# A change to a kernel

A Trainium2 kernel in raw Bass. Each change is traced through the code before it is run; then its result is given, and at the end why.

## The inputs

From the reference program:

~~~python
D_MODEL = 1024
BATCH = 1
SEQ = 256
DEPTH = 2
D_A = D_MODEL // 2
HEAD_A = 64
N_HEADS_A = D_A // HEAD_A
LORA_DECAY = 64
LORA_ICLR = 64
LORA_GATE = 128
N_DIR = 2
C_RWKV = 3 * D_A + N_DIR * LORA_DECAY + N_DIR * LORA_ICLR + LORA_GATE
RWKV_SPLITS = [D_A, 2 * D_A, 3 * D_A, 3 * D_A + N_DIR * LORA_DECAY,
               3 * D_A + N_DIR * LORA_DECAY + N_DIR * LORA_ICLR]
DECAY_SCALE = math.exp(-0.5)
GN_EPS = 64e-5
HEAD_B = 64
D_B = D_MODEL // 2
N_HEADS_B = D_B // (2 * HEAD_B)
C_ATTN = 3 * D_B
ALIBI_MAX_EXP = 8.0
Q_BLOCK = 128
N_BRANCH = 2
C_IN = C_RWKV + C_ATTN + N_BRANCH * D_MODEL
D_FF = ((8 * D_MODEL // 3 + 127) // 128) * 128
NORM_EPS = 1e-6
GRID_W = 64
CTX_LEN = 256
N_EVEN = (DEPTH + 1) // 2
N_ODD = DEPTH // 2
HEAD_DIM = 64
ATTN_HEADS = 8
KV_HEADS = 2
GQA_GROUP = ATTN_HEADS // KV_HEADS
WINDOW = 128
ATTN_BLOCK = 128
ROPE_BASE = 10000.0
GMLP_GROUPS = 8
GMLP_DIM = 64
CHUNK = 128
Q_W = ATTN_HEADS * HEAD_DIM
KV_W = KV_HEADS * HEAD_DIM
def setup_inputs(seed=0):
    out = dict(first_inputs(seed))
    for name, value in second_inputs(seed + 1).items():
        if name != "x":
            out[name + "_2"] = value
    return out
def setup_inputs(seed=0):
    import zlib
    import numpy as np
    out = dict(_drawn_inputs(seed))
    spreads = {}
    factors = {'norm_ffn1': 3.026,
     'k_k': 5.515,
     'ln_x_g': 5.241,
     'ln_x_b': 4.5,
     'q_gain': 4.32,
     'k_gain': 4.563,
     'subln_g': 3.882,
     'norm_ffn2': 3.954,
     'ctx_2': 3.808,
     'norm1_g_2': 6.81,
     'norm2_g_2': 35.608,
     'attn_sink_2': 8.0,
     'gmlp_b_s_2': 32.531,
     'pool_scale_2': 30.259}
    for name, (base, spread) in spreads.items():
        noise = np.random.default_rng([zlib.crc32(name.encode()), seed]).standard_normal(out[name].shape)
        drawn = base * np.exp(spread * noise) if base else spread * noise
        out[name] = __import__('jax').numpy.asarray(drawn.astype(out[name].dtype))
    for name, factor in factors.items():
        out[name] = (out[name] * factor).astype(out[name].dtype)
    return out
~~~

## The kernel

This version passes the check below. Parts that the changes do not touch are left out, as marked.

~~~python
import math
from contextlib import ExitStack
import numpy as np
import concourse.bass as bass
from concourse import mybir
F32 = mybir.dt.float32
F32R = mybir.dt.float32r
U32 = mybir.dt.uint32
ALU = mybir.AluOpType
ACT = mybir.ActivationFunctionType
AX = mybir.AxisListType
P = 128
D = 1024
SEQ = 256
NT = SEQ // P
KC = D // P
DEPTH = 2
BANK = 512
DA = D // 2
HA = 64
NHA = DA // HA
# ... lines 22 to 24 left out
C_IN = C_RWKV + C_ATTN + 2 * D
# ... lines 26 to 29 left out
EPS = 1e-6
# ... lines 31 to 33 left out
QW, KVW, AW = 512, 128, 512
# ... lines 35 to 37 left out
PH, NK, TOPK = 8, 128, 16
SLOTS = PH * TOPK
FAR = -1e30
RING = 10
DIAGS = 4
# ... lines 43 to 48 stand in the diff
    parts = {}
    i = np.arange(P)
# ... lines 51 to 57 left out
    before = [row < col, row > col]
# ... lines 59 to 90 left out
def pool_table():
    t = np.arange(SEQ)
    pool = []
    for w in POOL_WINDOWS:
        lo, hi = np.clip(t - w // 2, 0, SEQ), np.clip(t + w // 2, 0, SEQ)
# ... lines 96 to 99 left out
    def __init__(self, nc, eng, vector):
        self.nc, self.eng, self.on_vector = nc, eng, vector
# ... lines 102 to 104 left out
    def tt(self, out, a, b, op, free=False):
        self._order(free)
        return self.nc.vector.tensor_tensor(out, a, b, op)
    def mul(self, out, a, b, free=False):
        return self.tt(out, a, b, ALU.mult, free)
    def add(self, out, a, b, free=False):
        return self.tt(out, a, b, ALU.add, free)
    def sub(self, out, a, b, free=False):
        return self.tt(out, a, b, ALU.subtract, free)
    def ts(self, out, a, s1, op0, s2=None, op1=None, free=False):
        self._order(free)
        if op1 is None:
            return self.nc.vector.tensor_scalar(out, a, s1, None, op0)
        return self.nc.vector.tensor_scalar(out, a, s1, s2, op0, op1)
    def stt(self, out, a, s, b, op0, op1, free=False):
        self._order(free)
        return self.nc.vector.scalar_tensor_tensor(out=out, in0=a, scalar=s, in1=b, op0=op0, op1=op1)
    def dot(self, out, a, b, total, free=False):
# ... lines 123 to 125 left out
    def sum(self, out, a, free=False):
        self._order(free)
        return self.nc.vector.reduce_sum(out, a, AX.X)
    def max(self, out, a, free=False):
        self._order(free)
        return self.nc.vector.reduce_max(out, a, AX.X)
    def copy(self, out, a, free=False):
        self._order(free)
        if self.on_vector:
            return self.nc.vector.tensor_copy(out, a)
        return self.nc.scalar.copy(out, a)
    def recip(self, out, a, free=False):
        self._order(free)
        return self.nc.vector.reciprocal(out, a)
    def fn(self, out, a, func, scale=1.0, bias=0.0, total=None, free=False):
        self._order(free)
        kw = {} if total is None else {"accum_out": total}
        return self.nc.scalar.activation(out, a, func, bias=bias, scale=scale, **kw)
class Semaphores:
    def __init__(self, nc, ctx, names):
        self.sets = [{name: ctx.enter_context(nc.semaphore(f"{name}_{half}")) for name in names} for half in range(2)]
        self.now = 0
# ... lines 148 to 153 left out
class Kernel:
    def __init__(self, nc, ctx, sems):
        self.nc, self.ctx = nc, ctx
        self.sem, self.names = Semaphores(nc, ctx, sems), 0
        self.rows = [ctx.enter_context(nc.semaphore(f"row{r}")) for r in range(RING)]
# ... lines 159 to 165 left out
        self.X = self.sb("residual", [P, NT, D])
# ... lines 167 to 170 left out
        self.squares = self.sb("square_sums", [P, NT, 2])
        self.junk = self.sb("squares_out", [P, BANK])
        self.raw = self.sb("raw_weights", [P, 2, TILE])
        self.ps = ctx.enter_context(nc.psum_tensor("banks", [P, 8, BANK], F32))
# ... lines 175 to 182 left out
    def const(self, name):
        at, n, shape = self.place[name]
        a = self.C[:, at:at + n]
        if len(shape) == 1:
            return a
        names = "abc"[:len(shape)]
        return a.rearrange(f"p ({' '.join(names)}) -> p {' '.join(names)}", **dict(zip(names, shape)))
    def bank(self, b, *dims):
        a = self.ps[:, b, :]
        if dims:
            n = int(np.prod(dims))
            names = "abc"[:len(dims)]
            a = a[:, 0:n].rearrange(f"p ({' '.join(names)}) -> p {' '.join(names)}", **dict(zip(names, dims)))
        return a
    def clear(self):
        self.nc.gpsimd.sem_clear(self.sem.span())
        self.sem.now = 1 - self.sem.now
# ... lines 200 to 207 left out
    S = k.sem
# ... lines 209 to 237 left out
    turned, copied_v, copied_s = k.sem["turned"], k.sem["copied_v"], k.sem["copied_s"]
    ident = k.const("ident")
# ... lines 240 to 271 left out
def norm_stage(k, x, gain, out, scale_row=None, shift_row=None, ahead=None, turned_to=None, extra=()):
    nc = k.nc
    loaded, squared, rooted = k.sem["loaded"], k.sem["squared"], k.sem["rooted"]
    group = lambda to, n: to[:, n % 2 * 4:n % 2 * 4 + 4, n // 2 * P:n // 2 * P + P]
    reduced = k.sem["reduced"]
    with ExitStack() as c:
        g = k.sb("gain", [P, D], ctx=c)
        junk = k.sb("junk", [P, D], ctx=c)
        ss = k.sb("square_sums", [P, NT], ctx=c)
        rs = k.sb("root", [P, NT], ctx=c)
# ... lines 282 to 300 left out
                        act.wait_ge(k.sem["turned"], n + 1)
                        o.copy(group(turned_to.hi, n), k.bank(n, 4, P), free=True).then_inc(k.sem["copied_s"], 1)
# ... lines 303 to 307 left out
                        pe.wait_ge(k.sem["stored"], n // 2 + 1)
# ... lines 309 to 312 left out
                        last.then_inc(k.sem["turned"], 1)
# ... lines 314 to 328 left out
                    last.then_inc(k.sem["stored"], 1)
                if turned_to is not None:
                    for n in range(2 * NT):
                        dve.wait_ge(k.sem["copied_s"], n + 1)
# ... lines 333 to 345 left out
    def __init__(self, hi, lo):
        self.hi, self.lo = hi, lo
    def __getitem__(self, at):
        return Split(self.hi[at], self.lo[at])
    def rearrange(self, *a, **kw):
        return Split(self.hi.rearrange(*a, **kw), self.lo.rearrange(*a, **kw))
def split_sb(k, name, shape, ctx, at=(0, 0)):
    both = []
# ... lines 354 to 359 left out
        k.nc.tensor.matmul(k.bank(bank), k.const("ident"), k.C[:, 0:BANK], start=True, stop=True)
def multiply(nc, out, lhs, rhs, start, stop):
    nc.tensor.matmul(out, lhs.hi, rhs.hi, start=start, stop=False)
    nc.tensor.matmul(out, lhs.hi, rhs.lo, start=False, stop=False)
    return nc.tensor.matmul(out, lhs.lo, rhs.hi, start=False, stop=stop)
def turn_split_stage(k, jobs, beside=None):
    nc = k.nc
    turned, high, low = k.sem["turned"], k.sem["copied_s"], k.sem["copied_v"]
# ... lines 368 to 374 left out
                    last = nc.tensor.transpose(k.bank(n % 8)[:, c * P:c * P + P], src, k.const("ident"))
# ... lines 376 to 393 left out
    def __init__(self, tiles, pieces, depth=2, start=0):
        self.tiles, self.pieces, self.depth, self.start = tiles, pieces, depth, start
# ... lines 396 to 399 left out
    def raw(self, k, t, u):
        room = k.raw[:, :, :].rearrange("p a n -> p (a n)")
        n = 2 * TILE // self.depth
        return room[:, self.place(t, u) * n:(self.place(t, u) + 1) * n]
# ... lines 404 to 415 left out
    def ready(self, before):
        return sorted((max([t for t in range(before.tiles) if set(before.quarters(t)) & set(self.quarters(n))], default=-1), n)
                      for n in range(min(self.depth, self.tiles)))
# ... lines 419 to 424 left out
def row_weights(w, tiles, width, kc=KC, **places):
# ... lines 426 to 428 left out
    def __init__(self, w, cols, start=0):
        super().__init__(cols // 256, None, start=start)
        self.view, self.cols = w.rearrange("(k p) n -> p k n", p=P), cols
# ... lines 432 to 453 left out
class SideSums:
    BOTH = ((1, 7), (1, 4))
    HALF = KC // 2
    BLOCKS = ([(0, 4), (0, 0), (0, 5), (0, 6), (0, 7), (0, 8), (0, 9), (0, 1), (0, 10), (0, 11), (1, 10), (1, 11)],
              [(1, 0), (0, 2), (1, 1), (1, 2), (0, 3), (1, 3), (1, 4), (1, 5), (1, 6), (1, 7), (1, 8), (1, 9)])
    def __init__(self, k, tiles, bias, sums, ctx_sums, both, which, room):
        self.k, self.tiles, self.biases, self.sums, self.ctx_sums, self.which = k, tiles, bias, sums, ctx_sums, which
        self.both = both
        self.w, self.acc = room
# ... lines 463 to 492 left out
    def make(self, o, i):
# ... lines 494 to 499 left out
        for kc_ in range(self.HALF):
            o.eng.drain()
            w = self.w[:, i % 2, kc_ * BANK:(kc_ + 1) * BANK]
            for who in range(2 if n // 2 in self.both else 1):
                at = who * KC + n % 2 * self.HALF + kc_
                acc, c = self.acc[:, u, who], k.cond[:, at:at + 1]
# ... lines 506 to 511 stand in the diff
        for i in range(2):
            c = 2 * n + i
            yield (c, self.k.bank(4 + n)[:, i * P:(i + 1) * P], self.hT.hi[:, c, j * P:(j + 1) * P],
                   self.hT.lo[:, c, j * P:(j + 1) * P])
    def act(self, act, o, cast_piece):
        act.wait_ge(self.k.sem["reduced"], 1)
        o.fn(self.rs[:, :], self.rs[:, :], ACT.Sqrt).then_inc(self.k.sem["rooted"], 1)
        for n in range(PIECES):
            cast_piece(n)
            self.act_copies(act, o, 0, n)
        for n in range(KC // 2):
            self.act_copies(act, o, 1, n)
    def act_copies(self, act, o, j, n):
        act.wait_ge(self.k.sem["turned"], j * KC // 2 + n + 1)
        for c, bank, hi, _ in self.chunks(j, n):
            last = o.fn(hi, bank, ACT.Copy, scale=self.gain(c), free=True)
        last.then_inc(self.k.sem["copied_s"], 1)
    def dve(self, dve, o, low_piece):
        k, rs = self.k, self.rs
        o.add(rs[:, :], k.squares[:, :, 0], k.squares[:, :, 1])
        o.ts(rs[:, :], rs[:, :], 1.0 / D, ALU.mult, EPS, ALU.add).then_inc(k.sem["reduced"], 1)
        dve.wait_ge(k.sem["rooted"], 1)
        o.recip(rs[:, :], rs[:, :])
        self.dve_scale(o, 0, False)
        for n in range(PIECES):
            low_piece(n)
            self.dve_lows(dve, o, 0, n)
            if n == 0:
# ... lines 540 to 545 stand in the diff
        dve.wait_ge(self.k.sem["copied_s"], j * KC // 2 + n + 1)
        for c, bank, hi, lo in self.chunks(j, n):
            last = o.stt(lo, bank, self.gain(c), hi.bitcast(F32), ALU.mult, ALU.subtract, free=True)
        last.then_inc(self.k.sem["copied_v"], 1)
    def turn(self, pe, j):
        k = self.k
        if j == 0:
            keep_warm(k, 0, 2)
        pe.wait_ge(k.sem["stored"], j + 1)
        for n in range(KC // 2):
            if j:
                pe.wait_ge(k.sem["copied_v"], n + 1)
            for c, bank, _, _ in self.chunks(j, n):
                last = k.nc.tensor.transpose(bank, self.xn[:, j, c * P:(c + 1) * P], k.const("ident"))
            last.then_inc(k.sem["turned"], 1)
# ... lines 561 to 566 stand in the diff
        self.shift = lambda c: columns[:, 0, c:c + 1]
    def whole(self, n):
        return self.k.junk[:, n % 2 * 2 * P:(n % 2 + 1) * 2 * P].rearrange("p (c t) -> p c t", t=P)
    def act_copies(self, act, o, j, n):
        at = j * KC // 2 + n
        act.wait_ge(self.k.sem["turned"], at + 1)
        if at >= 2:
            act.wait_ge(self.k.sem["copied_v"], at - 1)
        for c, bank, _, _ in self.chunks(j, n):
            last = o.fn(self.whole(n)[:, c % 2, :], bank, ACT.Identity, scale=self.gain(c), bias=self.shift(c), free=True)
        last.then_inc(self.k.sem["copied_s"], 1)
    def dve_lows(self, dve, o, j, n):
        dve.wait_ge(self.k.sem["copied_s"], j * KC // 2 + n + 1)
        hi, lo = (x[:, 2 * n:2 * n + 2, j * P:(j + 1) * P] for x in (self.hT.hi, self.hT.lo))
        o.copy(hi, self.whole(n), free=True)
        o.sub(lo, self.whole(n), hi.bitcast(F32)).then_inc(self.k.sem["copied_v"], 1)
# ... lines 583 to 589 left out
def stream(k, block, wts, ahead, size, parts, done, done_per, finish_steps, act_steps=None, side=None, head=None, act_end=None,
           extra=()):
    nc = k.nc
    high, low = k.sem["high"], k.sem["low"]
    tiles, per = wts.tiles, wts.per_tile()
    base = [f * 1 for f in k.fills]
# ... lines 596 to 604 stand in the diff
        for t in range(first, min(depth, tiles)):
            wts.load(k, sp, t, t % 2)
        for last, n in early:
            if last < 0:
                ahead.load(k, sp, n, n % 2)
# ... lines 610 to 616 stand in the diff
        else:
            side.load(sp, 0)
            side.load(sp, 1)
            for t in range(depth, tiles):
                load(t, t % 2, t // 2)
                if t > depth:
# ... lines 623 to 629 stand in the diff
        if extra:
            sp.wait_ge(k.sem["written"], 16 * len(extra))
    @block.scalar
    def _(act):
        def part(t, u, m):
            sem = wts.sem(t, u)
            raw = wts.raw(k, t, u)
            act.wait_ge(k.arrived[sem], (m if depth == 2 else t // depth) * per + (base[sem] + per))
# ... lines 638 to 642 left out
        def first_piece(n):
            raw, cs = wts.raw(k, 0, 0), pieces(0)[n]
# ... lines 645 to 652 left out
        if head is not None:
            head.act(act, o, first_piece)
        else:
# ... lines 656 to 661 stand in the diff
        if act_end is not None:
            act_end(act, o)
    @block.vector
    def _(dve):
        o = Ops(nc, dve, True)
        def part(t, u, m):
            raw = wts.raw(k, t, u)
            for n, cs in enumerate(pieces(t)):
                early = isinstance(t, int) and t == 1 and n < PIECES - 1
# ... lines 671 to 677 stand in the diff
            raw, cs = wts.raw(k, 0, 0), pieces(0)[n]
            dve.wait_ge(high, n + 1)
            nc.vector.tensor_tensor(parts.lo[:, 0, cs], raw[:, cs], parts.hi[:, 0, cs].bitcast(F32), ALU.subtract).then_inc(low, 1)
        if head is not None:
            head.dve(dve, o, first_piece)
        else:
# ... lines 684 to 689 stand in the diff
                both(1, 1, 0)
            wts.each(dve, 2, tiles, both)
# ... lines 692 to 694 left out
                side.make(o, t - 1)
        finish_steps(dve, o, tiles - 1, (tiles - 1) % 2)
# ... lines 697 to 712 stand in the diff
def linear_stage(k, lhs, wts, width, finish, ahead=None, groups=NT, head=None, extra=(), act_end=None):
# ... lines 714 to 725 stand in the diff
                    if head is not None and isinstance(t, int) and t == 0:
                        head.turn(pe, j)
                    for kc_ in range(KC):
# ... lines 729 to 735 stand in the diff
                tile(t, t, 0)
            steps(pe, 2, wts.tiles, tile)
        def finish_steps(dve, o, t, u):
            for j in range(groups):
                dve.wait_ge(summed, t * groups + (j + 1))
                finish(o, t, j, k.bank(u * groups + j)[:, 0:width]).then_inc(drained, 1)
        stream(k, block, wts, ahead, size, parts, summed, groups, finish_steps, head=head, extra=extra, act_end=act_end)
    k.clear()
def linear_sum_stage(k, lhsT, kc, wts, finish, ahead=None, side=None, squares=False, extra=()):
# ... lines 745 to 747 left out
    with ExitStack() as c, nc.Block() as block:
        parts = split_sb(k, "weight_parts", [P, 2, step * D], c)
# ... lines 750 to 762 left out
                        last.then_inc(k.sem["summed"], 1)
# ... lines 764 to 768 left out
                    dve.wait_ge(k.sem["summed"], b + 1)
                    last = finish(o, b // 2, b % 2, k.bank(b))
                    if squares:
                        last.then_inc(k.sem["stored"], 1)
        stream(k, block, wts, ahead, step * D, parts, used, 1, finish_steps, side=side,
               act_end=(lambda act, o: square_pieces(k, act, o, k.sem["stored"])) if squares else None, extra=extra)
    k.clear()
class ContextKV:
    def __init__(self, k, a):
        self.k, self.a = k, a
        quarters = k.raw[:, 1, :].rearrange("p (q n) -> p q n", q=2)
        self.xT = quarters[:, 0].rearrange("p (c t) -> p c t", t=SEQ)
        self.w = quarters[:, 1].rearrange("p (c n) -> p c n", n=2 * KVW)
        self.shift = k.junk[:, 0:2 * KVW]
        self.root = k.squares[:, :, 0]
        self.kv = None
# ... lines 785 to 791 left out
        self.sums = k.sb("modulation_sums", [P, 2, 2 * D], ctx=c)
        self.wide = self.sums[:, 0, 0:D].rearrange("p (c t) -> p c t", t=P)
    def sp(self, sp):
        a, S = self.a, self.k.sem
# ... lines 796 to 822 left out
    def dve_columns(self, dve, o):
# ... lines 824 to 827 left out
        o.copy(folded, made, free=True)
        gain = k.gains[:, DEPTH * 3 * KC:(DEPTH * 3 + 1) * KC]
# ... lines 830 to 842 left out
def swiglu(k, gain, w_in, w_out, ahead, side_part, extra=()):
    nc = k.nc
    S = k.sem
    IN, OUT = w_in.tiles, w_out.tiles
    size, quarter = KC * BANK, 2 * D
# ... lines 848 to 850 left out
    with ExitStack() as c:
        room = k.sb("side_weights", [P, 2, SideSums.HALF * BANK], ctx=c), k.sb("side_sums", [P, 2, 2, BANK], ctx=c)
        hT = split_sb(k, "normedT", [P, KC, SEQ], c)
        rs = k.sb("root", [P, NT], ctx=c)
# ... lines 855 to 877 stand in the diff
                for t in range(2, IN):
                    sp.wait_ge(S["low"], in_low(t - 2))
                    w_in.load(k, sp, t, t % 2)
                    if t > 2:
                        side.step(sp, t - 3)
                for n in range(4):
                    sp.wait_ge(S["low"], in_low(IN - 2 + n // 2))
# ... lines 885 to 895 left out
                if extra:
                    sp.wait_ge(S["loaded"], 16 * len(extra))
            @block.tensor
            def _(pe):
                def sums(t, j):
                    w = slot(parts, t % 2, k=KC, n=BANK)
# ... lines 902 to 911 stand in the diff
                def turn(t):
                    pe.wait_ge(S["drained"], (t + 1) * NT)
                    if t >= 2:
                        pe.wait_ge(S["hid_low"], t - 1)
                    for s in range(2):
                        for j in range(NT):
                            last = nc.tensor.transpose(k.bank(4 + t % 2)[:, s * SEQ + j * P:s * SEQ + (j + 1) * P],
                                                       gated[:, t % 2 * NT + j, s * P:(s + 1) * P], k.const("ident"))
                    last.then_inc(S["hid_turned"], 1)
                def out_sums(n, which):
                    w = place(ring, n).rearrange("p (s n) -> p s n", n=D)
                    for b in which:
                        j, half = b // 2, b % 2
                        if n == 0 and b == 2:
                            pe.wait_ge(S["drained"], (IN - 1) * NT)
                        for s in range(2):
                            last = multiply(nc, k.bank(acc[b]), actT[:, n * 2 + s, j * P:(j + 1) * P],
                                            w[:, s, half * BANK:(half + 1) * BANK], n + s == 0, n == OUT - 1 and s == 1)
# ... lines 930 to 939 stand in the diff
                    sums(t, 1)
# ... lines 941 to 952 left out
            def _(act):
                o = Ops(nc, act, False)
                def first_piece(n):
# ... lines 956 to 963 stand in the diff
                    if t >= 2:
                        act.wait_ge(S["summed"], (t - 1) * NT)
                    for n in range(PIECES if t == 1 else 1):
                        early = t == 1 and n < PIECES - 1
                        cs = slice(n * cut, (n + 1) * cut) if t == 1 else slice(0, size)
                        nc.scalar.copy(parts.hi[:, t % 2, cs], w_in.raw(k, t, t % 2)[:, cs]).then_inc(
                            S["second_high" if early else "high"], 1)
                def cast_out(n):
                    sem = w_out.sem(n, n % 2)
                    act.wait_ge(k.arrived[sem], base[sem] + (n // 4 + 1) * w_out.per_tile())
                    if n < 4:
                        act.wait_ge(S["summed"], (IN - 1 + n // 2) * NT)
                    else:
                        act.wait_ge(S["used"], n - 3)
# ... lines 978 to 990 stand in the diff
                    squash(t - 1, 1)
                cast_out(0)
                cast_out(1)
                squash(IN - 1, 0)
                hidden_high(IN - 2)
                squash(IN - 1, 1)
                cast_out(2)
                cast_out(3)
                hidden_high(IN - 1)
# ... lines 1000 to 1013 stand in the diff
                def split(t):
                    for n in range(PIECES if t == 1 else 1):
                        early = t == 1 and n < PIECES - 1
                        cs = slice(n * cut, (n + 1) * cut) if t == 1 else slice(0, size)
# ... lines 1018 to 1021 left out
                        nc.vector.tensor_tensor(parts.lo[:, t % 2, cs], w_in.raw(k, t, t % 2)[:, cs],
                                                parts.hi[:, t % 2, cs].bitcast(F32),
                                                ALU.subtract).then_inc(S["second_low" if early else "low"], 1)
                def split_out(n):
                    dve.wait_ge(S["high"], out_low(n))
                    nc.vector.tensor_tensor(place(ring.lo, n), w_out.raw(k, n, n % 2), place(ring.hi, n).bitcast(F32),
                                            ALU.subtract).then_inc(S["low"], 1)
# ... lines 1029 to 1035 stand in the diff
                    o.sub(actT.lo[:, hs, :], k.bank(4 + t % 2, 2, SEQ), actT.hi[:, hs, :].bitcast(F32),
                          free=True).then_inc(S["hid_low"], 1)
# ... lines 1038 to 1043 stand in the diff
                    gate(t - 1, 1)
                    if t in makes:
# ... lines 1046 to 1060 left out
                for b in range(2 * NT):
# ... lines 1062 to 1064 left out
                    o.stt(x, k.bank(acc[b]), 0.5, x, ALU.mult, ALU.add, free=True).then_inc(S["stored"], 1)
        for wts in (w_in, w_out):
            for t in range(wts.tiles):
# ... lines 1068 to 1074 stand in the diff
    cw = C_RWKV // 4
    l0 = 3 * DA
# ... lines 1077 to 1079 left out
    with ExitStack() as c:
# ... lines 1081 to 1083 left out
        low = k.sb("low", [P, NT, 3 * P], ctx=c)
        lowT = k.sb("lowT", [P, 3, SEQ], ctx=c)
        nrm = k.sb("norms", [P, NT, NHA], ctx=c)
        parts = split_sb(k, "weight_parts", [P, 2, size], c)
# ... lines 1088 to 1093 left out
        with nc.Block() as block:
# ... lines 1095 to 1147 left out
                        last = nc.tensor.transpose(k.bank(4 + j)[:, n * P:(n + 1) * P], low[:, j, n * P:(n + 1) * P], k.const("ident"))
# ... lines 1149 to 1165 left out
            def _(act):
                o = Ops(nc, act, False)
                def cast(i):
# ... lines 1169 to 1172 left out
                    cut = size // PIECES if i == 0 else size
                    for at in range(0, size, cut):
                        nc.scalar.copy(parts.hi[:, u, at:at + cut], k.raw[:, u, at:at + cut]).then_inc(S["high"], 1)
                def take(n):
                    act.wait_ge(S["used"], 2 * n + 2)
# ... lines 1178 to 1184 stand in the diff
                        o.fn(dst[:, n // 2, n % 2, :], dst[:, n // 2, n % 2, :], ACT.Sigmoid, free=True).then_inc(S["squashed"], 1)
                for i in range(4):
# ... lines 1187 to 1218 left out
            def _(dve):
                o = Ops(nc, dve, True)
                def split(i):
                    u = i % 2
                    cut = size // PIECES if i == 0 else size
# ... lines 1224 to 1296 left out
def rwkv(k, gain, w_proj, w_rest, proj, mu, w0, w2, a0, a2, g2, k_k, k_a, r_k, row_loads, columns, out, out_b, lamc, lam_now, ahead,
# ... lines 1298 to 1300 left out
    with ExitStack() as c:
        p = proj
        sig = k.sb("decay_sigmoid", [P, 2, NT, DA], ctx=c)
        kk = k.sb("kk", [P, NT, DA], ctx=c)
        kd = k.sb("k_dir", [P, 2, NT, DA], ctx=c)
        beta = k.sb("beta", [P, 2, NT, DA], ctx=c)
        bonus = k.sb("bonus", [P, NT, NHA], ctx=c)
        r, kx, v = (p[:, :, n * DA:(n + 1) * DA] for n in range(3))
        gate = kx
# ... lines 1310 to 1325 stand in the diff
        gain_col = k.sb("qk_gain", [P, 1], ctx=c)
# ... lines 1327 to 1333 left out
class Milestones:
    def __init__(self, names):
        self.names = names
# ... lines 1337 to 1345 left out
class QkNorm:
    HEADS = 2 * NHA
    def __init__(self, k, qk, bonus, v, gate, lamc, rows_, columns, ln, out, c, other):
        self.k, self.qk, self.bonus, self.v, self.gate, self.lamc = k, qk, bonus, v, gate, lamc
# ... lines 1350 to 1359 left out
    def load(self, sp):
        S = self.k.sem
        gain, bias, vectors, sub = self.rows
# ... lines 1363 to 1369 left out
    def head(self, j, n):
        return self.qk[:, j, n * HA:(n + 1) * HA]
    def act_squares(self, act, o):
        S = self.k.sem
# ... lines 1374 to 1384 left out
        act.wait_ge(self.k.sem["drained"], 1)
# ... lines 1386 to 1389 left out
        S = self.k.sem
# ... lines 1391 to 1414 left out
        j, part = (level - 1) // 2, (level - 1) % 2
# ... lines 1416 to 1708 left out
    S = k.sem
# ... lines 1710 to 1780 left out
                        nc.tensor.matmul(spot(n)[:, mm, :], C("ident"), alibi[:, j, h, :], start=True, stop=False)
# ... lines 1782 to 1786 left out
                def turn(n):
                    pe.wait_ge(S["got"], n + 1)
                    if n >= 2:
                        pe.wait_ge(S["copied_s"], n - 1)
                    for kc in range(2):
                        last = nc.tensor.transpose(k.bank(2 + n % 2)[:, kc * P:kc * P + P],
                                                   lg[:, n % 3, 0, kc * P:kc * P + P], C("ident"))
                    last.then_inc(S["turned"], 1)
# ... lines 1795 to 1969 left out
    S = k.sem
# ... lines 1971 to 1975 left out
    banks = ((5, 6, 4, 7), (0, 1, 2, 3), (0, 1, 2, 3))
# ... lines 1977 to 1985 left out
        parts = split_sb(k, "weight_parts", [P, 3, quarter], c)
# ... lines 1987 to 1990 left out
        def raw(t):
            wts, n = tiles[t]
            return wts.raw(k, n, n % 2)
# ... lines 1994 to 2011 left out
                def turn(n):
                    if n >= 4:
                        pe.wait_ge(S["drained"], n + 1)
                    for i, src in enumerate(jobs[n][0]):
                        last = nc.tensor.transpose(k.bank(n)[:, i * P:(i + 1) * P], src, k.const("ident"))
                    last.then_inc(S["turned"], 1)
# ... lines 2018 to 2073 left out
                def copy(n):
                    act.wait_ge(S["turned"], n + 1)
                    nc.scalar.copy(jobs[n][1].hi, k.bank(n, 4, P)).then_inc(S["copied_s"], 1)
# ... lines 2077 to 2164 left out
        for wts in list(w_br) + [w_mix]:
# ... lines 2166 to 2174 left out
    def gain(n):
        return lambda c: k.gains[:, bass.ds(l * (3 * KC) + (n * KC + c), 1)]
# ... lines 2177 to 2182 left out
    after = lambda w: 2 * (1 + w.start) % 4
# ... lines 2184 to 2186 left out
        proj = k.sb("projected", [P, NT, C_IN], ctx=c)
        oa = k.sb("branch_a", [P, NT, DA], ctx=c)
        flat = lambda name: a[name].rearrange("l h n -> l (h n)")[bass.ds(l, 1), :]
        lamc = k.sb("lambda_constants", [P, 2], ctx=c)
# ... lines 2191 to 2212 left out
    def __init__(self, k, mod, ones):
        self.k, self.ones = k, ones
        self.rows_ = [mod[:, (4 + n) * BANK:(5 + n) * BANK] for n in range(8)]
        self.banks = (0, 1, 2, 3, 7, 0, 2, 3)
# ... lines 2217 to 2231 left out
    both = np.stack([np.stack([cos, cos], 2), np.stack([-sin, sin], 2)], 1).astype(np.float32)
# ... lines 2233 to 2251 left out
    S = k.sem
# ... lines 2253 to 2284 left out
                        nc.tensor.matmul(k.bank((n + e) % 4)[:, 0:SEQ], C("ident"), room.window[:, j, :],
                                         start=False, stop=True).then_inc(S["summed"], 1)
                def turn(n):
                    pe.wait_ge(S["exped"], 2 * n + 1)
                    if n >= 2:
                        pe.wait_ge(S["copied_s"], n - 1)
                    for kc in range(4):
                        last = nc.tensor.transpose(k.bank(4 + n % 2)[:, kc * P:kc * P + P],
                                                   lg[:, n % 4, kc * P:kc * P + P], C("ident"))
                    last.then_inc(S["turned"], 1)
# ... lines 2295 to 2487 left out
    def __init__(self, room, w):
        self.room, self.view = room, w.rearrange("(k p) n -> p k n", p=P)
# ... lines 2490 to 2550 left out
    def __init__(self, k, rs, h, i, j, gain, shift=None, added=None):
        self.k, self.rs, self.i, self.j, self.gain, self.shift = k, rs[:, j:j + 1], i, j, gain, shift
        self.h, self.added = h, added
# ... lines 2554 to 2561 left out
    def act_root(self, act, o):
        act.wait_ge(self.k.sem["reduced"], self.i + 1)
        o.fn(self.rs, self.rs, ACT.Sqrt, free=True).then_inc(self.k.sem["rooted"], 1)
# ... lines 2565 to 2579 left out
    def dve(self, dve, o):
        self.dve_sums(dve, o)
        self.dve_scale(dve, o)
class OutHead:
    NORMS = 0
    SUMS = ((4, 5), (2, 3))
    def __init__(self, k, a, mod, h, choice, wts, scratch):
        self.k, self.a, self.mod, self.wts, self.scratch = k, a, mod, wts, scratch
        self.mix = mod[:, 0:2 * D].rearrange("p (j d) -> p j d", j=NT)
        self.mT = choice.s[:, 1].rearrange("p e n -> p (e n)").rearrange("p (c t) -> p c t", t=SEQ)
        self.gain = h[:, 1, :]
# ... lines 2591 to 2623 left out
    def act(self, act, o):
        self.copies(act, o.copy, 0, self.k.sem["shifted"])
    def add(self, dve, o, b):
        k, j, half = self.k, b // 2, b % 2
        dve.wait_ge(k.sem["got"], b + 1)
        gated_residual(k, self.mod[:, 2 * D:3 * D], k.bank(self.SUMS[j][half]), o, j, half, self.scratch).then_inc(k.sem["used"], 1)
# ... lines 2630 to 2640 left out
class PoolHead:
    NORMS = 1
    SUMS = ((0, 1), (2, 3))
    def __init__(self, k, a, mod, h, rs):
        self.k, self.a, self.mod, self.h = k, a, mod, h
        self.means = k.raw[:, 0, 0:4 * BANK].rearrange("p (g s t) -> p g s t", g=4, s=NT)
        self.pw = k.raw[:, 0, 4 * BANK:8 * BANK].rearrange("p (g k e) -> p g k e", g=4, k=2)
        self.pT = k.raw[:, 1, 0:4 * BANK].rearrange("p (c t) -> p c t", t=SEQ)
        self.norm = Norm(k, rs, h, 0, 1, mod[:, D:2 * D], mod[:, 0:D])
# ... lines 2650 to 2679 left out
    def act(self, act, o):
        k = self.k
        self.norm.act_squares(act, o)
        self.norm.act_root(act, o)
        for cc in range(KC):
            act.wait_ge(k.sem["pre_done"], cc + 1)
            o.copy(self.pT[:, cc, :], k.bank(cc)[:, 0:SEQ], free=True).then_inc(k.sem["shifted"], 1)
    def add(self, dve, o, b):
        k, j, half = self.k, b // 2, b % 2
        cs = slice(half * BANK, (half + 1) * BANK)
        dve.wait_ge(k.sem["got"], b + 1)
        o.add(k.X[:, j, cs], k.X[:, j, cs], k.bank(self.SUMS[j][half]), free=True).then_inc(k.sem["used"], 1)
# ... lines 2692 to 2709 left out
    def __init__(self, k, mod, h, choice, room, head, c):
        self.k, self.h, self.choice, self.room, self.head = k, h, choice, room, head
        self.hT = mod[:, 0:2 * D].rearrange("p (c t) -> p c t", t=SEQ)
        self.qT = k.sb("queriesT", [P, 2, 2, P], ctx=c)
        self.skT = k.sb("sub_keysT", [P, 2, P], ctx=c)
# ... lines 2715 to 3050 left out
def kernel(**inputs):
# ... lines 3052 to 3076 left out
    a["mod_sums"] = nc.dram_tensor("mod_sums", (DEPTH, P, 6 * D), F32).ap()
# ... lines 3078 to 3085 left out
~~~

## The check

Each version is built for the chip and then run in the instruction-level simulator with its race detector on. The run must end, and the outputs must be finite and agree with the reference within bounds. A version can fail by a data race, a semaphore race, a deadlock, NaN or inf, wrong values, a read of memory that it has not written, or a refusal by the build. The simulator fills memory that was never written with NaN and refuses most reads of bytes that still belong to an earlier tile.

## Change 1, to the kernel above

~~~diff
--- before.py
+++ after.py
@@ -43,6 +43,8 @@
 HEADS = NT * PH
 TILE = KC * BANK
 PIECES = 4
+QUARTERS = (0, 2, 4, 6, 8)
+FINE = (0, 1, 2, 4, 6, 8)
 WPROJ = 384
 LINE = 256
 def constant_table():
@@ -506,6 +508,7 @@
                 last = o.stt(acc, w, c, acc, ALU.mult, ALU.add, free=True)
         last.then_inc(k.sem["side_done"], 1)
 class NormHead:
+    BOUNDS = QUARTERS
     def __init__(self, k, gain, hT, xn, rs):
         self.k, self.gain, self.hT, self.xn, self.rs = k, gain, hT, xn, rs
     def chunks(self, j, n):
@@ -540,6 +543,10 @@
                 self.dve_scale(o, 1, True)
         for n in range(KC // 2):
             self.dve_lows(dve, o, 1, n)
+    def act_root(self, act, o):
+        pass
+    def dve_root(self, dve, o):
+        pass
     def dve_scale(self, o, j, free):
         o.ts(self.xn[:, j, :], self.k.X[:, j, :], self.rs[:, j:j + 1], ALU.mult, free=free).then_inc(self.k.sem["stored"], 1)
     def dve_lows(self, dve, o, j, n):
@@ -561,6 +568,55 @@
     def ready(self, pe, j, kc):
         if kc % 2 == 0:
             pe.wait_ge(self.k.sem["copied_v"], j * KC // 2 + kc // 2 + 1)
+class RawHead:
+    BOUNDS = FINE
+    def __init__(self, k, gain, hT, rs):
+        self.k, self.gain, self.hT, self.rs = k, gain, hT, rs
+    def bank(self, c):
+        return self.k.bank(4 + c % 4)[:, c // 4 * SEQ:(c // 4 + 1) * SEQ]
+    def turn(self, c):
+        k = self.k
+        for j in range(NT):
+            last = k.nc.tensor.transpose(self.bank(c)[:, j * P:(j + 1) * P], k.X[:, j, c * P:(c + 1) * P], k.const("ident"))
+        last.then_inc(k.sem["turned"], 1)
+    def first_tile(self, pe, w, banks, summed):
+        k = self.k
+        for c in range(4):
+            self.turn(c)
+        for c in range(KC):
+            pe.wait_ge(k.sem["copied_v"], c + 1)
+            if c in self.BOUNDS:
+                pe.wait_ge(k.sem["low"], self.BOUNDS.index(c) + 1)
+            for j in range(NT):
+                last = multiply(k.nc, banks[j], self.hT[:, c, j * P:(j + 1) * P], w[:, c, :], c == 0, c == KC - 1)
+                if c == KC - 1:
+                    last.then_inc(summed, 1)
+            if c < 4:
+                self.turn(c + 4)
+    def act(self, act, o, cast_piece):
+        k = self.k
+        for c in range(KC):
+            if c in self.BOUNDS:
+                cast_piece(self.BOUNDS.index(c))
+            act.wait_ge(k.sem["turned"], c + 1)
+            o.fn(self.hT.hi[:, c, :], self.bank(c), ACT.Copy, scale=self.gain(c), free=True).then_inc(k.sem["copied_s"], 1)
+    def act_root(self, act, o):
+        act.wait_ge(self.k.sem["reduced"], 1)
+        o.fn(self.rs[:, :], self.rs[:, :], ACT.Sqrt).then_inc(self.k.sem["rooted"], 1)
+    def dve(self, dve, o, low_piece):
+        k, rs = self.k, self.rs
+        o.add(rs[:, :], k.squares[:, :, 0], k.squares[:, :, 1])
+        o.ts(rs[:, :], rs[:, :], 1.0 / D, ALU.mult, EPS, ALU.add).then_inc(k.sem["reduced"], 1)
+        for c in range(KC):
+            if c in self.BOUNDS:
+                low_piece(self.BOUNDS.index(c))
+            dve.wait_ge(k.sem["copied_s"], c + 1)
+            o.stt(self.hT.lo[:, c, :], self.bank(c), self.gain(c), self.hT.hi[:, c, :].bitcast(F32), ALU.mult, ALU.subtract,
+                  free=True).then_inc(k.sem["copied_v"], 1)
+    def dve_root(self, dve, o):
+        dve.wait_ge(self.k.sem["rooted"], 1)
+        o.recip(self.rs[:, :], self.rs[:, :]).then_inc(self.k.sem["reduced"], 1)
+        dve.drain()
 class ShiftedHead(NormHead):
     def __init__(self, k, columns, hT, xn, rs):
         super().__init__(k, lambda c: columns[:, 1, c:c + 1], hT, xn, rs)
@@ -596,9 +652,12 @@
     depth = wts.depth
     first = min(depth, tiles) if k.preloaded else 0
     early = [] if ahead is None else ahead.ready(wts)
+    bounds = QUARTERS if head is None else head.BOUNDS
+    first_pieces = len(bounds) - 1
     def pieces(t):
         if isinstance(t, int) and t < 2:
-            return [slice(n * size // PIECES, (n + 1) * size // PIECES) for n in range(PIECES)]
+            cuts = QUARTERS if t else bounds
+            return [slice(a * size // KC, b * size // KC) for a, b in zip(cuts, cuts[1:])]
         return [slice(0, size)]
     @block.sync
     def _(sp):
@@ -610,7 +669,7 @@
         for dst, src in extra:
             sp.dma_start(dst, src).then_inc(k.sem["written"], 16)
         def load(t, u, m):
-            sp.wait_ge(low, t + (PIECES - depth))
+            sp.wait_ge(low, t + (first_pieces - depth))
             wts.load(k, sp, t, u)
         if side is None:
             wts.each(sp, depth, tiles, load)
@@ -623,7 +682,7 @@
                     side.step(sp, t - depth - 1)
         for last, n in early:
             if last >= 0:
-                sp.wait_ge(low, last + PIECES)
+                sp.wait_ge(low, last + first_pieces)
                 ahead.load(k, sp, n, n % 2)
         if side is not None:
             side.end(sp)
@@ -656,6 +715,8 @@
             part(0, 0, 0)
         if tiles > 1:
             both(1, 1, 0)
+        if head is not None:
+            head.act_root(act, o)
         wts.each(act, 2, tiles, both)
         if act_steps is not None:
             act_steps(act, o, tiles - 1, (tiles - 1) % 2)
@@ -671,7 +732,7 @@
                 if early:
                     dve.wait_ge(k.sem["second_high"], n + 1)
                 else:
-                    dve.wait_ge(high, n + 1 if isinstance(t, int) and t == 0 else t + PIECES)
+                    dve.wait_ge(high, n + 1 if isinstance(t, int) and t == 0 else t + first_pieces)
                 nc.vector.tensor_tensor(parts.lo[:, u, cs], raw[:, cs], parts.hi[:, u, cs].bitcast(F32),
                                         ALU.subtract).then_inc(k.sem["second_low"] if early else low, 1)
         def first_piece(n):
@@ -684,6 +745,8 @@
             part(0, 0, 0)
         def both(t, u, m):
             part(t, u, m)
+            if head is not None and isinstance(t, int) and t == 1:
+                head.dve_root(dve, o)
             finish_steps(dve, o, t - 1, 1 - u)
         if side is None:
             if tiles > 1:
@@ -697,16 +760,16 @@
     for t in range(tiles):
         k.fills[wts.sem(t, t % 2)] += per
     k.preloaded = ahead is not None
-def wait_split(k, pe, t, part, n_parts):
+def wait_split(k, pe, t, part, n_parts, first=PIECES):
     if isinstance(t, int) and t == 0:
         if part * PIECES % n_parts == 0:
             pe.wait_ge(k.sem["low"], part * PIECES // n_parts + 1)
     elif isinstance(t, int) and t == 1:
         if part * PIECES % n_parts == 0:
             piece = part * PIECES // n_parts
-            pe.wait_ge(*(k.sem["second_low"], piece + 1) if piece < PIECES - 1 else (k.sem["low"], 1 + PIECES))
+            pe.wait_ge(*(k.sem["second_low"], piece + 1) if piece < PIECES - 1 else (k.sem["low"], 1 + first))
     elif part == 0:
-        pe.wait_ge(k.sem["low"], t + PIECES)
+        pe.wait_ge(k.sem["low"], t + first)
 def slot(parts, u, **dims):
     names = " ".join(dims)
     return parts[:, u, :].rearrange(f"p ({names}) -> p {names}", **dims)
@@ -714,12 +777,16 @@
     nc = k.nc
     summed, drained = k.sem["summed"], k.sem["drained"]
     size = KC * width
+    first = PIECES if head is None else len(head.BOUNDS) - 1
     with ExitStack() as c, nc.Block() as block:
         parts = split_sb(k, "weight_parts", [P, 2, size], c)
         @block.tensor
         def _(pe):
             def tile(t, u, m):
                 w = slot(parts, u, k=KC, n=width)
+                if isinstance(head, RawHead) and isinstance(t, int) and t == 0:
+                    head.first_tile(pe, w, [k.bank(j)[:, 0:width] for j in range(NT)], summed)
+                    return
                 for j in range(groups):
                     if not (isinstance(t, int) and t < 2):
                         pe.wait_ge(drained, t * groups + (j + 1 - 2 * groups))
@@ -729,7 +796,7 @@
                         if head is not None and isinstance(t, int) and t == 0:
                             head.ready(pe, j, kc_)
                         if j == 0:
-                            wait_split(k, pe, t, kc_, KC)
+                            wait_split(k, pe, t, kc_, KC, first)
                         last = multiply(nc, k.bank(u * groups + j)[:, 0:width], lhs(kc_, j), w[:, kc_, :], kc_ == 0, kc_ == KC - 1)
                     last.then_inc(summed, 1)
             for t in range(min(2, wts.tiles)):
@@ -855,23 +922,23 @@
         actT = split_sb(k, "hiddenT", [P, NF, SEQ], c)
         gated = k.sb("hidden", [P, 4, 256], ctx=c)
         parts = split_sb(k, "weight_parts", [P, 2, size], c)
-        xn = room[0][:, 1, :].rearrange("p (j n) -> p j n", j=NT)
-        side, head = side_part(room), NormHead(k, gain, hT, xn, rs)
+        side, head = side_part(room), RawHead(k, gain, hT, rs)
+        first = len(head.BOUNDS) - 1
+        fine = [slice(a * BANK, b * BANK) for a, b in zip(head.BOUNDS, head.BOUNDS[1:])]
         cut = size // PIECES
         place = lambda x, n: x.rearrange("p u n -> p (u n)")[:, (n + 2) % 4 * quarter:((n + 2) % 4 + 1) * quarter]
         ring = Split(parts.hi[:, :, :], parts.lo[:, :, :])
         acc = (6, 7, 2, 3)
         def in_low(t):
-            return t + PIECES
+            return t + first
         def out_low(n):
-            return IN - 1 + PIECES + n + 1
+            return IN - 1 + first + n + 1
         with nc.Block() as block:
             @block.sync
             def _(sp):
                 side.load(sp, 0)
                 side.bias(sp, 0)
                 side.bias(sp, 2)
-                sp.wait_ge(S["turned"], KC)
                 side.load(sp, 1)
                 for dst, src in extra:
                     sp.dma_start(dst, src).then_inc(S["loaded"], 16)
@@ -902,10 +969,8 @@
                     if t >= 2:
                         pe.wait_ge(S["drained"], (t - 2) * NT + j + 1)
                     for kc_ in range(KC):
-                        if t == 0:
-                            head.ready(pe, j, kc_)
                         if j == 0:
-                            wait_split(k, pe, t, kc_, KC)
+                            wait_split(k, pe, t, kc_, KC, first)
                         last = multiply(nc, k.bank(t % 2 * NT + j), hT[:, kc_, j * P:(j + 1) * P], w[:, kc_, :],
                                         kc_ == 0, kc_ == KC - 1)
                     last.then_inc(S["summed"], 1)
@@ -930,10 +995,7 @@
                         if n == OUT - 1:
                             last.then_inc(S["done"], 1)
                     return last
-                head.turn(pe, 0)
-                sums(0, 0)
-                head.turn(pe, 1)
-                sums(0, 1)
+                head.first_tile(pe, slot(parts, 0, k=KC, n=BANK), [k.bank(j) for j in range(NT)], S["summed"])
                 for t in range(1, IN):
                     sums(t, 0)
                     turn(t - 1)
@@ -956,8 +1018,7 @@
                     sem = w_in.sem(0, 0)
                     if n == 0:
                         act.wait_ge(k.arrived[sem], base[sem] + w_in.per_tile())
-                    nc.scalar.copy(parts.hi[:, 0, n * cut:(n + 1) * cut],
-                                   w_in.raw(k, 0, 0)[:, n * cut:(n + 1) * cut]).then_inc(S["high"], 1)
+                    nc.scalar.copy(parts.hi[:, 0, fine[n]], w_in.raw(k, 0, 0)[:, fine[n]]).then_inc(S["high"], 1)
                 def cast(t):
                     sem = w_in.sem(t, t % 2)
                     act.wait_ge(k.arrived[sem], base[sem] + (t // 2 + 1) * w_in.per_tile())
@@ -978,13 +1039,17 @@
                     nc.scalar.copy(place(ring.hi, n), w_out.raw(k, n, n % 2)).then_inc(S["high"], 1)
                 def squash(t, j):
                     act.wait_ge(S["summed"], t * NT + j + 1)
-                    o.fn(gated[:, t % 2 * NT + j, :], k.bank(t % 2 * NT + j)[:, 0:256], ACT.Silu, free=True).then_inc(S["squashed"], 1)
+                    o.fn(gated[:, t % 2 * NT + j, :], k.bank(t % 2 * NT + j)[:, 0:256], ACT.Silu, scale=rs[:, j:j + 1],
+                         free=True).then_inc(S["squashed"], 1)
                 def hidden_high(t):
                     act.wait_ge(S["hid_turned"], t + 1)
                     o.copy(actT.hi[:, 2 * t:2 * t + 2, :], k.bank(4 + t % 2, 2, SEQ), free=True).then_inc(S["hid_high"], 1)
                 head.act(act, o, first_piece)
                 for t in range(1, IN):
                     cast(t)
+                    if t == 1:
+                        head.act_root(act, o)
+                        act.wait_ge(S["reduced"], 2)
                     squash(t - 1, 0)
                     if t >= 2:
                         hidden_high(t - 2)
@@ -1000,14 +1065,14 @@
                 for n in range(4, OUT):
                     cast_out(n)
                 for b in range(2 * NT):
-                    act.wait_ge(S["stored"], NT + b + 1)
+                    act.wait_ge(S["stored"], b + 1)
                     o.fn(k.junk[:, :], k.X[:, b // 2, b % 2 * BANK:(b % 2 + 1) * BANK], ACT.Square,
                          total=k.squares[:, b // 2, b % 2:b % 2 + 1])
             @block.vector
             def _(dve):
                 o = Ops(nc, dve, True)
                 def first_piece(n):
-                    cs = slice(n * cut, (n + 1) * cut)
+                    cs = fine[n]
                     dve.wait_ge(S["high"], n + 1)
                     nc.vector.tensor_tensor(parts.lo[:, 0, cs], w_in.raw(k, 0, 0)[:, cs], parts.hi[:, 0, cs].bitcast(F32),
                                             ALU.subtract).then_inc(S["low"], 1)
@@ -1029,7 +1094,8 @@
                 def gate(t, j):
                     v = t % 2 * NT + j
                     dve.wait_ge(S["squashed"], t * NT + j + 1)
-                    o.mul(gated[:, v, :], gated[:, v, :], k.bank(v)[:, 256:], free=True).then_inc(S["drained"], 1)
+                    o.stt(gated[:, v, :], k.bank(v)[:, 256:], rs[:, j:j + 1], gated[:, v, :], ALU.mult, ALU.mult,
+                          free=True).then_inc(S["drained"], 1)
                 def hidden_low(t):
                     dve.wait_ge(S["hid_high"], t + 1)
                     hs = slice(2 * t, 2 * t + 2)
@@ -1038,6 +1104,8 @@
                 head.dve(dve, o, first_piece)
                 for t in range(1, IN):
                     split(t)
+                    if t == 1:
+                        head.dve_root(dve, o)
                     gate(t - 1, 0)
                     if t >= 2:
                         hidden_low(t - 2)
@@ -1068,7 +1136,7 @@
                 k.fills[wts.sem(t, t % 2)] += wts.per_tile()
         k.preloaded = ahead is not None
         k.clear()
-def prepare(k, hT, wts, p, mu, w0, w2, a0, a2, g2, k_k, k_a, r_k, sig, kk, kd, beta, bonus, lamc, lam_now, t1):
+def prepare(k, hT, rs, wts, p, mu, w0, w2, a0, a2, g2, k_k, k_a, r_k, sig, kk, kd, beta, bonus, lamc, lam_now, t1):
     nc = k.nc
     S = k.sem
     size = KC // 2 * BANK
@@ -1178,7 +1246,7 @@
                     for j in range(NT):
                         to = p[:, j, C_RWKV + n * BANK:C_RWKV + (n + 1) * BANK]
                         func = ACT.Copy if n < C_ATTN // BANK else ACT.Sigmoid
-                        o.fn(to, k.bank(n % 2 * NT + j), func, free=True).then_inc(S["drained"], 1)
+                        o.fn(to, k.bank(n % 2 * NT + j), func, scale=rs[:, j:j + 1], free=True).then_inc(S["drained"], 1)
                 def squash(dst, first):
                     for n in range(4):
                         act.wait_ge(S["biased"], first + n + 1)
@@ -1310,16 +1378,16 @@
         with ExitStack() as c1:
             hT = split_sb(k, "normedT", [P, KC, SEQ], c1)
             rs = k.sb("root", [P, NT], ctx=c1)
-            xn = sig[:, :, :, :].rearrange("p g j n -> p (g j n)").rearrange("p (j n) -> p j n", j=NT)
             with ExitStack() as c2:
                 extra, act_end = (), None
                 if context is not None:
                     cx = k.sb("context", [P, NT, D], ctx=c2)
                     extra, act_end = [(cx[:, :, :], context.a["ctx_2"][0].rearrange("(j p) d -> p j d", p=P))], context.act_squares(cx, 1)
                 linear_stage(k, lambda c_, j: hT[:, c_, j * P:j * P + P], w_proj, WPROJ,
-                             lambda o, t, j, bank: o.copy(proj[:, j, bass.ds(t * WPROJ, WPROJ)], bank, free=True), w_rest,
-                             head=NormHead(k, gain, hT, xn, rs), extra=extra, act_end=act_end)
-            prepare(k, hT, w_rest, p, mu, w0, w2, a0, a2, g2, k_k, k_a, r_k, sig, kk, kd, beta, bonus, lamc, lam_now, out)
+                             lambda o, t, j, bank: o.ts(proj[:, j, bass.ds(t * WPROJ, WPROJ)], bank, rs[:, j:j + 1], ALU.mult,
+                                                        free=True), w_rest,
+                             head=RawHead(k, gain, hT, rs), extra=extra, act_end=act_end)
+            prepare(k, hT, rs, w_rest, p, mu, w0, w2, a0, a2, g2, k_k, k_a, r_k, sig, kk, kd, beta, bonus, lamc, lam_now, out)
         qT = k.sb("queryT", [P, 2, NT, 2, NPAIR, CH], ctx=c)
         move = k.sb("transition", [P, 2, NT, 2, NPAIR, HA], ctx=c)
         fresh = k.sb("fresh_state", [P, 2, NT, 2, NPAIR, HA], ctx=c)
~~~

### Trace

1. The hunks, in order.
- Constants: `QUARTERS` and `FINE`, piece boundaries in units of one chunk of KC = 8.
- `NormHead`: gets `BOUNDS`, plus empty `act_root` and `dve_root`.
- `RawHead`: transposes X itself into banks 4 to 7; touches hT, rs, turned, copied_s, copied_v, low, reduced, rooted.
- `stream`: piece counts come from the head; root hooks follow tile 1's weights on ACT and DVE.
- `wait_split`, `linear_stage`: `first` replaces PIECES; `first_tile` for a RawHead.
- `swiglu`: xn goes, the `turned` wait on SP goes, `fine` slices, rs in `squash` and `gate`, `stored` counts lowered by NT.
- `prepare`, `rwkv`: rs passed on and applied on evacuation; xn on `sig` goes.

2. Algebra. The old head formed X·rs, transposed it and scaled by gain. The new one stores `hT` = X^T·gain, and a token's rs is applied to output rows. Banks j hold tokens of half j in partitions, so `rs[:, j:j + 1]` is the right per-partition scalar. The consumers are: `o.ts(proj..., bank, rs[:, j:j + 1], ALU.mult)` for the projection; `scale=rs` in `take`; `Silu(rs·a)` in `squash`; `(bank·rs)·gated` in `gate`. C_RWKV is 1536 + 128 + 128 + 128 = 1920 = 5·384, so w_proj covers it, and `take` covers C_ATTN + 2D = 3584 = 7 banks. For all printed uses of hT, the scale is applied exactly once.

3. Pieces. FINE gives slices 0-1, 1-2, 2-4, 4-6, 6-8: five pieces. On ACT, c = 0, 1, 2, 4, 6 calls `cast_piece(0..4)`; boundary 8 is never reached by range(8). DVE calls `low_piece` at the same c. PE waits low ≥ 1, 2, 3, 4, 5 at those c. With c = 3, chunk 3 lies in piece 2, already awaited at c = 2. In swiglu `fine` is a·512 to b·512, and the slot view is k-major with n = 512; in `stream`, size 3072 gives steps of 384. Both match.

4. Counts of low and high. Tile 0 gives 5, tile 1's last piece makes 6, tile t makes t + 5. `in_low(t)` = t + 5; `out_low(0)` = IN - 1 + 5 + 1, the next increment. In `stream`, `load` waits t + 5 - depth, which is tile t - depth's count; `ahead` waits last + 5; DVE waits high t + 5; `wait_split` waits 1 + first = 6 for tile 1's last piece. With no head the value is 4 and the old counts return. Lines 1018 to 1021, the high wait in swiglu's `split`, are left out; the printed neighbours take their counts from `in_low` and `out_low`.

5. Do the transposes collide in PSUM? `bank(c)` is bank 4 + c%4, columns 0-255 for c < 4 and 256-511 after. PE first issues turns 0 to 3 into four different banks. Each ACT read of chunk c waits turned ≥ c + 1, and the DVE read waits copied_s ≥ c + 1, so ACT and DVE are never on one chunk's bank together. Turn 4 re-enters bank 4 only after `pe.wait_ge(k.sem["copied_v"], c + 1)` with c = 0, when ACT and DVE have both left it. Turn 7 follows copied_v ≥ 4 likewise. ACT on chunk 4 and DVE on chunk 1, say, use banks 4 and 5. No collision.

6. Accumulation flags. The Trainium skill's PSUM page says a first matmul clears the bits of its whole bank on the 32-partition quadrants it writes. `first_tile` interleaves two groups, j = 0 in bank 0 and j = 1 in bank 1, each with start only at c = 0. The transposes sit in other banks and nothing is added there. Tile 1 goes to banks 2 and 3. Nothing is cleared mid-group.

7. Can the first tile hang? PE at c = 0 needs copied_v 1 and low 1. ACT casts piece 0, waits turned 1 (issued at once) and copies; DVE subtracts piece 0 and then makes chunk 0. PE multiplies, then turns chunk 4. ACT at c = 4 casts piece 3 and waits turned 5, which that turn gives. At c = 7 PE needs copied_v 8, hence turned 8, issued after c = 3. DVE's opening add and `ts` need only squares. It runs through.

8. The root. DVE increments reduced to 1; ACT, after tile 1's cast, waits 1, takes Sqrt and raises rooted; DVE, after splitting tile 1, waits rooted, takes the reciprocal, raises reduced to 2, and drains. Tile 1's cast has only early weights and arrival to wait for, and the split needs only that cast, so there is no cycle. In `stream` ACT places `head.act_root` after `both(1, 1, 0)`, and linear_stage passes no `act_steps`, so no hidden wait for drained tiles sits in front.

9. Who orders reads of rs? DVE's `finish_steps` and `gate` are `free=True`, so they take no drain of their own; the VectorE page warns that a same-engine read after write can be stale. The added `dve.drain()` stands between `recip` and the first reader. ACT's `squash` comes after `act.wait_ge(S["reduced"], 2)`. `prepare` reads rs in a later Block, and rs belongs to `c1`, which encloses that call. Each wait on reduced is met by one engine's increments only.

10. Removed waits. `sp.wait_ge(S["turned"], KC)` protected xn inside `room[0][:, 1, :]`; xn is gone, so `side.load(sp, 1)` overwrites nothing in use. `stored` received NT increments from `dve_scale`; those are gone, and the only printed ones left in swiglu are the final `stt`s, so `b + 1` is the exact count. turned, copied_s and copied_v reach 8 as formerly.

11. X and squares. PE now reads X directly. In swiglu the writes to X are the last `stt`s, behind the output sums that PE issues after the transposes, and each transpose's result has been awaited through copied_v. X from earlier comes from previous Blocks. ACT's final squares write, and `act_end` in rwkv, come after `act_root`'s wait on reduced ≥ 1; the non-free `ts` carrying that increment follows the add that reads `k.squares`. Ordered.

12. Operands. `stt` in `gate` has one PSUM tensor, one SBUF tensor and a [P, 1] SBUF scalar, all starting at partition 0, so the rule of one PSUM input holds. `ACT.Copy`, `Sigmoid` and `Silu` with a [P, 1] scale are legal by the ScalarE page. X is F32 like xn, with the same identity. The tensors in `RawHead`'s ACT copy and DVE `stt` are [P, 256] on every side. No SBUF buffer is added.

13. Other heads. `ShiftedHead` inherits QUARTERS and the empty hooks, so `first` is 4. `OutHead` and `PoolHead` have `act(self, act, o)` without a piece argument, so they do not reach `stream` as heads. `RawHead` has no `ready`, but `tile` returns before that call for t = 0.

14. Weighing. No fault is found. The riskiest new access is the transpose of chunk c + 4 into a bank that chunk c occupied, closed by `pe.wait_ge(k.sem["copied_v"], c + 1)`; next is the free read of rs, closed by `dve.drain()`. What remains is the unseen high wait in `split`. The forecast is a pass.

Verdict before the run: it passes the check (chance of passing: 85 in 100).

### Result

The version passed the check. It also gave the right result on a Trainium2 chip.

## Why change 1 passed

A near version failed with a data race:

~~~text
PsumBankConflict: PSUM bank conflict (core 0): Activation READ(banks) and the earlier PE WRITE(banks) both use PSUM bank 4, partitions 0-31, and nothing orders them: the earlier instruction is PE instruction #4 and engine Activation is only synchronized with PE instructions through #2.
Prior Instruction I-205 :  PE Matmult out=[dt.float32@banks_set+2432:[[4096, 128], [1, 128]]] in=[dt.float32@constants_1_set:[[2772, 128], [1, 128]], dt.float32@residual_2_set+1152:[[2048, 128], [1, 128]]] start_tensor_calc=True stop_tensor_calc=True is_transpose=True tile_size=(128, 128) tile_position=(0, 0)  update:S[turned_1]++1
[cut]
~~~

From that version to this one:

~~~diff
--- before.py
+++ after.py
@@ -574,14 +574,14 @@
         self.k, self.gain, self.hT, self.rs = k, gain, hT, rs
     def bank(self, c):
-        return self.k.bank(4 + c // 2)[:, c % 2 * SEQ:(c % 2 + 1) * SEQ]
-    def turn(self, pe):
+        return self.k.bank(4 + c % 4)[:, c // 4 * SEQ:(c // 4 + 1) * SEQ]
+    def turn(self, c):
         k = self.k
-        for c in range(KC):
-            for j in range(NT):
-                last = k.nc.tensor.transpose(self.bank(c)[:, j * P:(j + 1) * P], k.X[:, j, c * P:(c + 1) * P], k.const("ident"))
-            last.then_inc(k.sem["turned"], 1)
+        for j in range(NT):
+            last = k.nc.tensor.transpose(self.bank(c)[:, j * P:(j + 1) * P], k.X[:, j, c * P:(c + 1) * P], k.const("ident"))
+        last.then_inc(k.sem["turned"], 1)
     def first_tile(self, pe, w, banks, summed):
         k = self.k
-        self.turn(pe)
+        for c in range(4):
+            self.turn(c)
         for c in range(KC):
             pe.wait_ge(k.sem["copied_v"], c + 1)
@@ -592,4 +592,6 @@
                 if c == KC - 1:
                     last.then_inc(summed, 1)
+            if c < 4:
+                self.turn(c + 4)
     def act(self, act, o, cast_piece):
         k = self.k
~~~

The easiest place to break was PSUM banks 4 to 7, where PE transposes chunks of X while ACT and DVE read earlier chunks. `self.k.bank(4 + c % 4)` gives the first four chunks four different banks, and `self.turn(c + 4)` follows `pe.wait_ge(k.sem["copied_v"], c + 1)`, so a bank is written again only after ACT and DVE have both left it.

The near version used `4 + c // 2`, which puts chunks 0 and 1 both in bank 4, and issued all transposes at once. ACT's wait for `turned` 1 covers chunk 0 only. The message shows exactly this: an Activation read of bank 4 against a PE transpose reading `residual_2_set+1152`. With D = 1024, an offset of 1024 + 128 is j = 1, chunk 1, so the write is chunk 1's second transpose, PE instruction #4, while ACT is synchronized only through #2, chunk 0's second. The ACT read is likely chunk 0's copy; the message does not print that instruction.

The deciding rule is in the message and on the skill's PSUM page: two engines on one bank and quadrant must be ordered, even at different columns. The code supplies the order through `copied_v`.

The trace in hindsight. The forecast was right. Step 5 decided it: it checked the bank map and the re-entry into bank 4 behind `copied_v`, which is what separates this version from the near one. Its example, chunk 4 in bank 4 and chunk 1 in bank 5, recounts correctly, as do the five pieces of step 3 and the counts t + 5 of step 4. Step 4 left the `high` wait in `split` (left-out lines) open; the pass settles that for the simulator. Step 9's `dve.drain()` closes the free DVE reads of `rs`, and the chip run also gave the right result.

To carry over. When a change lets one engine fill PSUM ahead of readers on other engines, map each chunk to its bank and check that the next write into that bank and quadrant is ordered after every earlier reader, or that the readers wait for that write too, even at other columns.
